# A change to a kernel

A Trainium2 kernel in raw Bass. Each change is traced through the code before it is run; then its result is given, and at the end why.

## The inputs

From the reference program:

~~~python
D_MODEL = 1024
BATCH = 1
SEQ = 256
DEPTH = 2
CHUNK = 64
N_META = 16
Q_BLOCK = 128
EPS = 1e-6
ROPE_THETA = 10000.0
RET_HEADS = 4
RET_QK_DIM = 128
RET_V_DIM = 128
RET_QK_W = RET_HEADS * RET_QK_DIM
RET_WIDTH = RET_HEADS * RET_V_DIM
MLA_HEADS = 4
MLA_NOPE = 128
MLA_ROPE = 64
MLA_V = 128
MLA_Q_RANK = 256
MLA_KV_RANK = 128
MLA_WIDTH = MLA_HEADS * MLA_V
MIX_WIDTH = RET_WIDTH + MLA_WIDTH
IN_SIZES = (RET_QK_W, RET_QK_W, RET_WIDTH, RET_WIDTH, MLA_Q_RANK, MLA_KV_RANK, MLA_ROPE)
D_IN = sum(IN_SIZES)
IN_SPLITS = tuple(int(s) for s in np.cumsum(IN_SIZES)[:-1])
D_FF = 3584
N_EXPERTS = 8
TOP_K = 2
N_DENSE = (DEPTH + 1) // 2
N_MOE = DEPTH // 2
kernel_name = "hybrid_retention_mla_moe_chunk_causal"
_drawn_inputs = setup_inputs
def setup_inputs(seed: int = 0) -> dict:
    key = jax.random.key(seed)
    ks = jax.random.split(key, 24)
    f32 = jnp.float32
    def nrm(k, shape, fan_in):
        return jax.random.normal(k, shape, f32) * (fan_in ** -0.5)
    def gain(k, shape):
        return 1.0 + 0.02 * jax.random.normal(k, shape, f32)
    return {
        "x": jax.random.normal(ks[0], (BATCH, SEQ, D_MODEL), f32),
        "meta_tokens": jax.random.normal(ks[1], (N_META, D_MODEL), f32),
        "attn_norm": gain(ks[2], (DEPTH, D_MODEL)),
        "w_in": nrm(ks[3], (DEPTH, D_MODEL, D_IN), D_MODEL),
        "q_norm": gain(ks[4], (DEPTH, MLA_Q_RANK)),
        "w_uq": nrm(ks[5], (DEPTH, MLA_Q_RANK, MLA_HEADS * (MLA_NOPE + MLA_ROPE)), MLA_Q_RANK),
        "kv_norm": gain(ks[6], (DEPTH, MLA_KV_RANK)),
        "w_ukv": nrm(ks[7], (DEPTH, MLA_KV_RANK, MLA_HEADS * (MLA_NOPE + MLA_V)), MLA_KV_RANK),
        "ret_out_gain": gain(ks[8], (DEPTH, RET_WIDTH)),
        "mla_out_gain": gain(ks[9], (DEPTH, MLA_WIDTH)),
        "w_out": nrm(ks[10], (DEPTH, MIX_WIDTH, D_MODEL), MIX_WIDTH),
        "ffn_norm": gain(ks[11], (DEPTH, D_MODEL)),
        "dense_w_gate": nrm(ks[12], (N_DENSE, D_MODEL, D_FF), D_MODEL),
        "dense_w_up": nrm(ks[13], (N_DENSE, D_MODEL, D_FF), D_MODEL),
        "dense_w_down": nrm(ks[14], (N_DENSE, D_FF, D_MODEL), D_FF),
        "router_w": nrm(ks[15], (N_MOE, D_MODEL, N_EXPERTS), D_MODEL),
        "moe_w_gate": nrm(ks[16], (N_MOE, N_EXPERTS, D_MODEL, D_FF), D_MODEL),
        "moe_w_up": nrm(ks[17], (N_MOE, N_EXPERTS, D_MODEL, D_FF), D_MODEL),
        "moe_w_down": nrm(ks[18], (N_MOE, N_EXPERTS, D_FF, D_MODEL), D_FF),
        "final_norm": gain(ks[19], (D_MODEL,)),
    }
def setup_inputs(seed=0):
    import zlib
    import numpy as np
    out = dict(_drawn_inputs(seed))
    spreads = {}
    factors = {'ret_out_gain': 4.641, 'final_norm': 8.163, 'q_norm': 3.572, 'ffn_norm': 3.396}
    for name, (base, spread) in spreads.items():
        noise = np.random.default_rng([zlib.crc32(name.encode()), seed]).standard_normal(out[name].shape)
        drawn = base * np.exp(spread * noise) if base else spread * noise
        out[name] = __import__('jax').numpy.asarray(drawn.astype(out[name].dtype))
    for name, factor in factors.items():
        out[name] = (out[name] * factor).astype(out[name].dtype)
    return out
~~~

## The kernel

This version passes the check below. Parts that the changes do not touch are left out, as marked.

~~~python
from contextlib import ExitStack
import numpy as np
import concourse.bass as bass
from concourse import mybir
F32 = mybir.dt.float32
F32R = mybir.dt.float32r
I32 = mybir.dt.int32
ALU = mybir.AluOpType
ACT = mybir.ActivationFunctionType
AX = mybir.AxisListType
P = 128
D = 1024
DK = D // P
META = 16
FRAMES = 256
L = META + FRAMES
CHUNK = 64
EPS = 1e-6
HEADS = 4
QR, KVR = 256, 128
ROPE = 64
SCALE = (P + ROPE) ** -0.5
DFF = 3584
EXPERTS = 8
CAP = 128
BIG = 1e30
SCRATCH = 13632
GAIN_AT = 10144
UNIT = 2048
SLOTS = 6
HSLOTS = 3
MOE_SLOTS = SLOTS + 1
AHEAD = HSLOTS - 1
UQ_COLS, UKV_COLS = 1536, 1024
DECAY, MASK = 384, 416
T1_COLS, T2_COLS = HEADS * DECAY + MASK, HEADS * L
ATTN_UNITS = 18
CHUNKS = DFF // 256
FFN_UNITS = 3 * CHUNKS
DENSE_AT = ATTN_UNITS
ATTN1_AT = ATTN_UNITS + FFN_UNITS
MOE_AT = 2 * ATTN_UNITS + FFN_UNITS
N_UNITS = MOE_AT + EXPERTS * FFN_UNITS
MOE_CHUNKS = DFF // 512
ROUNDS = FRAMES // CAP
PASSES = ROUNDS * EXPERTS
SLOT_COLS = PASSES + 1
U_UQ, U_UKV, U_RV, U_RG, U_T1, U_T2, U_WO = 6, 7, 8, 10, 12, 13, 14
G_ATTN, G_FFN, G_RET, G_MLA, G_Q, G_KV, G_COLS = 0, 16, 32, 40, 48, 52, 54
C_COS, C_SIN, C_COS64, C_SIN64 = 0, L, 2 * L, 3 * L
C_ID = 4 * L
C_TRI, C_IOTA = C_ID + P, C_ID + 2 * P
C_LOW = C_IOTA + CAP
C_PACK = C_LOW + EXPERTS * EXPERTS
C_ROW = C_PACK + 7 * P // 4
C_COLS = C_ROW + HEADS * P
TILES = [(META, P), (META + P, P), (0, META)]
OUTS = (["ckv", "kpe", "cq0", "cq1", "q0", "sckv", "scq", "q1", "q2", "q3", "k0", "k1", "k2", "k3",
         "qn0", "qn1", "qpe0", "qn2", "qpe1", "qn3", "kn0", "kn1", "kn2", "kn3", "v0", "v1", "v2",
         "rT0", "rT1", "rT2", "rT3", "rv0", "rv1", "rv2", "g0", "yM0", "g1", "yM1", "g2", "yM2", "yM3", "yR0", "sM", "yR1", "yR2", "bM0", "bM1", "bM2", "bM3",
         "yR3", "g3", "sR", "bR0", "bR1", "bR2", "bR3"])
N_OUTS = len(OUTS)
GROUPS = [(0, 4), (4, 6), (6, 7), (7, 8)]
ROPES = ["kpe", "q0", "q1", "q2", "q3", "k0", "k1", "k2", "k3", "qpe0", "qpe1"]
N_ROPES = len(ROPES)
DIRECT = (U_UQ, U_UKV, U_T1, U_T2)
def ffn_order():
    order = [("g", 0), ("u", 0)]
    for c in range(1, CHUNKS):
        order += [("g", c), ("u", c), ("d", c - 1)]
    return order + [("d", CHUNKS - 1)]
def moe_order():
    order = [(kind, 0, i) for kind in "gu" for i in range(2)]
    for c in range(1, MOE_CHUNKS):
        order += [(kind, c, i) for kind in "gu" for i in range(2)] + [("d", c - 1, i) for i in range(2)]
    return order + [("d", MOE_CHUNKS - 1, i) for i in range(2)]
FFN_ORDER = ffn_order()
FFN_POS = {key: n for n, key in enumerate(FFN_ORDER)}
MOE_ORDER = moe_order()
def is_direct(n):
    return (n - (ATTN1_AT if n >= ATTN1_AT else 0)) in DIRECT
SPLIT_OF = {}
DIRECT_OF = {}
for _n in range(MOE_AT):
    _t = DIRECT_OF if is_direct(_n) else SPLIT_OF
    _t[_n] = len(_t)
MOE_SPLIT = len(SPLIT_OF)
UNIT_OF = {v: k for k, v in SPLIT_OF.items()} | {MOE_SPLIT + n: MOE_AT + n for n in range(AHEAD)}
def build(nc, stream, h0, gains, router_w, fnorm, consts, out):
    with ExitStack() as ctx:
        def sb(name, shape, dt=F32):
            return ctx.enter_context(nc.sbuf_tensor(name, shape, dt))
        def sem(name):
            return ctx.enter_context(nc.semaphore(name))
        ring = sb("ring", [P, SLOTS, UNIT])
        w_hi = sb("w_hi", [P, HSLOTS, UNIT], F32R)
        w_lo = sb("w_lo", [P, HSLOTS, UNIT], F32R)
        hT = sb("hT", [P, DK, L])
# ... lines 99 to 102 left out
        half_a, half_b, half_c = [
            [parts[:, a:a + 4 * L].rearrange("p (k t) -> p k t", k=4) for a in (at, at + 4 * L)] for at in (0, 8 * L, 16 * L)]
        ad = parts[:, 16 * L:24 * L].rearrange("p (b f t) -> p b f t", b=4, f=2)
        ad_hi, ad_lo = [ad[:, 0], ad[:, 1]], [ad[:, 2], ad[:, 3]]
# ... lines 107 to 128 left out
        hn_rows = nc.dram_tensor("hn_rows", (FRAMES, D), F32).ap()
        acc_rows = nc.dram_tensor("acc_rows", (FRAMES + CAP, D), F32).ap()
        slot_rows = nc.dram_tensor("slot_rows", (P * SLOT_COLS, 2), I32).ap()
        at = [0]
        def carve(n):
            a = scratch[:, at[0]:at[0] + n]
            at[0] += n
            assert at[0] <= SCRATCH, at[0]
            return a
        def carve3(a, b):
            return carve(a * b).rearrange("p (a b) -> p a b", a=a)
        qT, kT, rg = carve3(HEADS, L), carve3(HEADS, L), carve3(HEADS, L)
        qn, kn = carve3(HEADS, L), carve3(HEADS, L)
        rv, vm = carve3(3, 512), carve3(3, 512)
        qpe, kpe, ckv, cq = carve3(2, L), carve(L), carve(L), carve3(2, L)
        raw = carve3(3, L)
        turned = rg[:, 0:3, :]
        rot = carve(L)
        std = carve3(HEADS, L)
        STx, STy = carve3(2, DECAY), carve3(2, L)
        at[0] = 0
        a_dense, sil_dense = carve3(2, L), carve3(2, L)
        at[0] = 0
        acc = carve3(2, D)
        hn_tok = carve3(2, D)
        sil_moe, a_moe = carve(512), carve(512)
        ye = carve(D)
        G = carve3(2, CAP)
        GWT = carve(FRAMES)
# ... lines 158 to 168 left out
        dev_tok = carve3(2, 4)
        assert at[0] <= GAIN_AT
        gain_row = scratch[:, GAIN_AT:GAIN_AT + D]
        x_rows = scratch[:, GAIN_AT + D:GAIN_AT + 2 * D]
# ... lines 173 to 177 left out
        bank = [ctx.enter_context(nc.psum_tensor(f"bank{i}", [P, 512], F32)) for i in range(8)]
# ... lines 179 to 218 left out
        def col(c, n=P):
            return c_sb[:, c:c + n]
        ident, tri = col(C_ID), col(C_TRI)
        def gain(c):
            return g_sb[:, c:c + 1]
        def slot(unit):
            return ring[:, unit % SLOTS, :]
        def moe_slot(m):
            s = m % MOE_SLOTS
            return ring[:, s, :] if s < SLOTS else hT[:, :, :].rearrange("p k t -> p (k t)")[:, 0:UNIT]
        def moe_arrivals(m):
            s = m % MOE_SLOTS
            return 16 * ((MOE_AT // SLOTS if s < SLOTS else 0) + m // MOE_SLOTS + 1)
        def arrived(eng, unit):
            eng.wait_ge(slot_in[unit % SLOTS], 16 * (unit // SLOTS + 1))
        def split(eng, unit):
            n = SPLIT_OF[unit]
            eng.wait_ge(split_lo, n + 1)
            return w_hi[:, n % HSLOTS, :], w_lo[:, n % HSLOTS, :]
        def base_of(layer):
            return 0 if layer == 0 else ATTN1_AT
        def o_(name, layer):
            return layer * N_OUTS + OUTS.index(name)
        def norm_bank(n):
            return bank[(7, 4, 7)[n]]
        def row(n, k):
            h = rows_in_halves[n][k // 4]
            return h[0][:, k % 4, :], h[1][:, k % 4, :]
        def row_gain(n, k):
            return gain((G_ATTN if n % 2 == 0 else G_FFN) + DK * (n // 2) + k)
        def p_of(h):
            return sq[:, h * 2 * L:h * 2 * L + MASK + META]
        used_cols = {U_UQ: UQ_COLS, U_UKV: UKV_COLS, U_T1: T1_COLS, U_T2: T2_COLS}
        block = ctx.enter_context(nc.Block())
        @block.sync
        def _(sp):
            def load(n, cols=UNIT):
                if n >= SLOTS:
                    old = n - SLOTS
                    if is_direct(old):
                        sp.wait_ge(direct_used, DIRECT_OF[old] + 1)
                    else:
                        sp.wait_ge(split_lo, SPLIT_OF[old] + 1)
                sp.dma_start(ring[:, n % SLOTS, 0:cols], stream[n, :, 0:cols]).then_inc(slot_in[n % SLOTS], 16)
            sp.dma_start(g_sb[:, :], gains).then_inc(gains_in, 16)
            def load_rows(q):
                sp.dma_start(hT[:, 2 * q:2 * q + 2, :], h0[:, 2 * q:2 * q + 2, :]).then_inc(x_in[q], 16)
            def load_half(j):
                c = slice(j * UNIT // 2, (j + 1) * UNIT // 2)
                sp.dma_start(ring[:, 0, c], stream[0, :, c]).then_inc(slot_in[0] if j else first_in, 16)
# ... lines 269 to 278 left out
            for n in range(3, MOE_AT):
                b = n - ATTN1_AT if n >= ATTN1_AT else n
                load(n, used_cols.get(b, UNIT) if b < ATTN_UNITS else UNIT)
                if n == ATTN1_AT + U_T2:
                    sp.wait_ge(rope_done, 2 * N_ROPES)
                    sp.dma_start(gain_row, fnorm[:, 1, :]).then_inc(gain_in, 16)
            def load_round(r):
                with sp.Fori(0, EXPERTS) as e:
                    it = r * EXPERTS + e
                    for m in range(FFN_UNITS):
                        if m == SLOTS:
                            sp.wait_ge(tok_free, 4)
                        before = SLOTS if 2 <= m < SLOTS else MOE_SLOTS
                        sp.wait_ge(split_lo, it * FFN_UNITS + (MOE_SPLIT + m - before + 1))
                        sp.dma_start(moe_slot(m), stream[e * FFN_UNITS + (MOE_AT + m), :, :]).then_inc(slot_in[m % MOE_SLOTS], 16)
# ... lines 294 to 350 left out
            def rows_of(n):
                pool.indirect_dma_start(
                    out=x_rows, out_offset=None, in_=hn_rows,
                    in_offset=bass.IndirectOffsetOnAxis(ap=slot_sb[:, n, 0:1], axis=0),
                    bounds_check=FRAMES - 1, oob_is_err=False).then_inc(rows_in, 16)
            def add_rows(n):
                pool.indirect_dma_start(
                    out=acc_rows, out_offset=bass.IndirectOffsetOnAxis(ap=slot_sb[:, n, 0:1], axis=0),
                    in_=ye, in_offset=None, compute_op=ALU.add).then_inc(acc_out, 16)
            def passes(first):
                for n in range(first, first + EXPERTS):
                    pool.wait_ge(gt_done, 2 * n + 2)
                    rows_of(n + 1)
                    if n:
                        pool.wait_ge(ye_ready, n + 1)
                        add_rows(n - 1)
            def take_back(count):
                pool.wait_ge(acc_out, 32 + 16 * (count - 1))
                pool.dma_start(acc[:, :, :], acc_rows[0:FRAMES, :].rearrange("(t p) d -> p t d", t=2)).then_inc(acc_in, 16)
# ... lines 370 to 378 left out
        def _(pe):
            used_up = []
            def release(i, inc):
                if inc is not None:
                    i.then_inc(inc, 1)
                elif used_up:
                    i.then_inc(*used_up.pop(0))
                return i
            def mm(dst, lhsT, rhs, start, stop, inc=None):
                return release(nc.tensor.matmul(dst, lhsT, rhs, start=start, stop=stop), inc)
            def turn(dst, src, inc=None):
                n = src.shape[0]
                return release(nc.tensor.transpose(dst, src, ident[0:n, 0:n]), inc)
            def mm3(dst, sta, mov, start, stop, inc=None):
                mm(dst, sta[0], mov[0], start, False)
                mm(dst, sta[1], mov[0], False, False)
                mm(dst, sta[0], mov[1], False, stop, inc)
            def keep_clock(count, b=6):
                for _ in range(count):
                    mm(bank[b][:, 0:P], ones, ones, True, True)
            def square_sum(n):
                pe.wait_ge(sq_summed, n + 1)
                mm(norm_bank(n)[:, 0:L], ones, sq3[:, 3, :], True, True, ms_done)
            def attention(layer):
                u0 = base_of(layer)
                def rot_bank(name, cols=L):
                    o = o_(name, layer)
                    if o >= 4:
                        pe.wait_ge(out_free, o - 3)
                    return bank[o % 4][:, 0:cols]
                def proj(name, unit, half):
                    dst = rot_bank(name)
                    w = [x.rearrange("p (k c) -> p k c", k=DK)[:, :, half * P:(half + 1) * P] for x in split(pe, u0 + unit)]
                    for k in range(DK):
                        mm3(dst, [x[:, k, :] for x in w], row(2 * layer, k), k == 0, k == DK - 1,
                            out_done if k == DK - 1 else None)
                    if half:
                        used_up.append((w_used, 1))
# ... lines 417 to 431 left out
                def ones_sum(name, srcs):
                    dst = rot_bank(name)
                    for i, x in enumerate(srcs):
                        mm(dst, ones, x, i == 0, i == len(srcs) - 1, out_done if i == len(srcs) - 1 else None)
                def up_q(name):
                    tile = int(name[-1]) + (2 if name[1] == "n" else 0)
                    dst = rot_bank(name)
                    if name == "qn0":
                        arrived(pe, u0 + U_UQ)
                        pe.wait_ge(c_ready, 3 * layer + 3)
                    w = slot(u0 + U_UQ)[:, 0:UQ_COLS].rearrange("p (k c) -> p k c", k=2)
                    for k in range(2):
                        mm(dst, w[:, k, tile * P:(tile + 1) * P], cq[:, k, :], k == 0, k == 1, out_done if k else None)
                def tok_rows(src, t):
                    p0, n = TILES[t]
                    return src[:, p0:p0 + n]
# ... lines 448 to 470 left out
                def prob_transposes(h):
                    x, y = pair(h)
                    pe.wait_ge(p2_ready, HEADS * layer + h + 1)
                    p = p_of(h)
                    a, b, m = p[:, 0:META + P], p[:, META + P:MASK], p[0:META, MASK:MASK + META]
                    turn(x[:, 0:P], a[:, META:META + P])
                    turn(x[:, P:2 * P], b[:, META:META + P])
                    turn(x[:, 2 * P:3 * P], b[:, META + P:L])
                    turn(y[0:META, 0:META], m)
                    turn(y[0:META, META:META + P], a[:, 0:META])
                    turn(y[0:META, META + P:L], b[:, 0:META], pt_done)
                def retention_scores(h):
                    x, y = pair(HEADS + h)
                    mm(x[:, 0:2 * P], kT[:, h, META:META + P], qT[:, h, META:L], True, True)
                    mm(x[:, 2 * P:3 * P], kT[:, h, META + P:L], qT[:, h, META + P:L], True, True)
                    mm(y[0:META, 0:L], kT[:, h, 0:META], qT[:, h, :], True, True, rs_done)
                def weigh(name, u, vals):
                    h = u % HEADS
                    dst = rot_bank(name)
                    if u < HEADS:
                        pe.wait_ge(pt_free, HEADS * layer + h + 1)
                    else:
                        pe.wait_ge(decayed, HEADS * layer + h + 1)
                    if u == 0:
                        pe.wait_ge(out_free, o_("rv2", layer) + 1)
                    if u == 2 * HEADS - 1:
                        used_up.append((direct_used, 2))
                    c = slice(h * P, (h + 1) * P)
                    b = u % 2
                    mm(dst, vals[0:META, 2, c], STy[0:META, b, :], True, False)
                    mm(dst[:, META:L], vals[:, 0, c], STx[:, b, 0:2 * P], False, False)
                    mm(dst[:, META + P:L], vals[:, 1, c], STx[:, b, 2 * P:3 * P], False, True, out_done)
                def pack_sum(name, odd):
                    dst = rot_bank(name)
                    pe.wait_ge(out_free, o_("yR3" if odd else "yM3", layer) + 1)
                    for h in range(HEADS):
                        mm(dst, col(C_PACK + 96 - 32 * h), sq3[:, 2 * h + odd, :], h == 0, h == HEADS - 1,
                           out_done if h == HEADS - 1 else None)
                def spread(name):
                    odd, h = name[1] == "R", int(name[2])
                    dst = rot_bank(name)
                    pe.wait_ge(pack_ready, 2 * layer + odd + 1)
                    q = slice(32 * h, 32 * h + 32)
                    mm(dst, col(C_ROW + h * P)[q, :], sq3[q, 2 * odd, :], True, True, out_done)
                proj_first(("ckv", "kpe"))
                proj("cq0", 1, 0)
                square_sum(2 * layer)
                pe.wait_ge(const_in, 16)
                proj("cq1", 1, 1)
                proj("q0", 2, 0)
                pe.wait_ge(out_free, o_("cq1", layer) + 1)
                ones_sum("sckv", [sq3[:, 0, :]])
                ones_sum("scq", [sq3[:, 1, :], sq3[:, 2, :]])
                for r, name in enumerate(ROPES[2:9], start=1):
                    proj(name, 2 + r // 2, r % 2)
                for name in OUTS[OUTS.index("qn0"):OUTS.index("kn0")]:
                    up_q(name)
                used_up.append((direct_used, 1))
                arrived(pe, u0 + U_UKV)
                w = slot(u0 + U_UKV)
                for h in range(HEADS):
                    mm(rot_bank(f"kn{h}"), w[:, h * P:(h + 1) * P], ckv, True, True, out_done)
                for t in range(3):
                    dst = rot_bank(f"v{t}", 512)[0:TILES[t][1], :]
                    mm(dst, tok_rows(ckv, t), w[:, 512:1024], True, True, out_done)
                used_up.append((direct_used, 1))
                latent_scores(0)
                latent_scores(1)
                for h in range(HEADS):
                    proj(f"rT{h}", U_RV + h // 2, h % 2)
                    if h in (1, 2):
                        latent_scores(1 + h)
                prob_transposes(0)
                for t in range(3):
                    p0, rows = TILES[t]
                    dst = rot_bank(f"rv{t}", 512)
                    pe.wait_ge(out_free, o_("rT3", layer) + 1)
                    for h in range(HEADS):
                        turn(dst[0:rows, h * P:(h + 1) * P], std[:, h, p0:p0 + rows], out_done if h == HEADS - 1 else None)
                proj("g0", U_RG, 0)
                prob_transposes(1)
                weigh("yM0", 0, vm)
                proj("g1", U_RG, 1)
                prob_transposes(2)
                weigh("yM1", 1, vm)
                proj("g2", U_RG + 1, 0)
                prob_transposes(3)
                weigh("yM2", 2, vm)
                retention_scores(0)
                weigh("yM3", 3, vm)
                retention_scores(1)
                weigh("yR0", 4, rv)
                pack_sum("sM", 0)
                retention_scores(2)
                weigh("yR1", 5, rv)
                retention_scores(3)
                weigh("yR2", 6, rv)
                spread("bM0")
                spread("bM1")
                spread("bM2")
                spread("bM3")
                weigh("yR3", 7, rv)
                proj("g3", U_RG + 1, 1)
                pack_sum("sR", 1)
                def wo(d, heads, last):
                    w = [x.rearrange("p (k c) -> p k c", k=DK)[:, :, (d % 2) * P:(d % 2 + 1) * P]
                         for x in split(pe, u0 + U_WO + d // 2)]
                    for k in heads:
                        if d == 0 and k < HEADS:
                            pe.wait_ge(mix_ready, 5 * layer + 2 + k)
                        m = [x[:, k % 4, p0:L] for x in (ret_parts if k < HEADS else mla_parts)[layer]]
                        inc = wo_done if last and k == 3 else mla_read if (d, k) == (DK - 1, DK - 1) else None
                        mm3(bank[(d + 4) % 8][:, p0:L], [x[:, k, :] for x in w], m, k == 4, last and k == 3, inc)
                    if last and d % 2:
                        used_up.append((w_used, 1))
                p0 = 0 if layer == 0 else META
                latent, retained = range(4, 8), range(4)
                pe.wait_ge(decayed, HEADS * (layer + 1))
                pe.wait_ge(mix_ready, 5 * layer + 1)
                for d in range(3):
                    wo(d, latent, False)
                for h in range(HEADS):
                    spread(f"bR{h}")
                wo(3, latent, False)
                pe.wait_ge(out_free, (layer + 1) * N_OUTS)
                wo(4, latent, False)
                wo(5, latent, False)
                for d in range(6):
                    wo(d, retained, True)
                if layer == 0:
                    wo(6, latent, False)
                    wo(7, latent, False)
                    wo(6, retained, True)
                    wo(7, retained, True)
                else:
                    wo(6, [*latent, *retained], True)
                    tokens(0)
                    wo(7, [*latent, *retained], True)
                    tokens(1)
            def tokens(part):
                added = 8 + DK * CHUNKS
                k0, k1 = (0, 6) if part == 0 else (6, 8)
                if part == 0:
                    pe.wait_ge(rw_ready, 1)
                for k in range(k0, k1):
                    pe.wait_ge(h_added, added + k + 1)
                    if k == 0:
                        pe.wait_ge(h_added, added + 6)
                    for t in range(2):
                        p0 = TILES[t][0]
                        mm(bank[t][:, 0:EXPERTS], hT[:, k, p0:p0 + P], rw_gain[:, k, :],
                           k == 0, k == DK - 1, lg_done if t == 1 and k == DK - 1 else None)
                for t in range(2):
# ... lines 624 to 664 left out
            def routing():
                pe.wait_ge(sel_ready, 1)
                pe.wait_ge(h_added, 16 + DK * CHUNKS)
                b = bank[2]
                mm(b[:, 0:8], tri, sel[:, 0, :], True, True)
                mm(b[:, 8:16], ones, sel[:, 0, :], True, False)
                mm(b[:, 8:16], tri, sel[:, 1, :], False, True)
                mm(b[:, 16:24], ones, sel[:, 0, :], True, False)
                mm(b[:, 16:24], ones, sel[:, 1, :], False, True, pos_done)
            def gather_first():
                pe.wait_ge(tok_free, 4)
                pe.wait_ge(g_ready, 1)
                for d in range(DK):
                    if d % 4 == 0:
                        pe.wait_ge(tokhn_ready, 2 * (d // 4) + 2)
                    for t in range(2):
                        mm(bank[7 - d // 4][:, (d % 4) * CAP:(d % 4 + 1) * CAP], hn_tok[:, t, d * P:(d + 1) * P],
                           G[:, t, :], t == 0, t == 1, gt_done if d % 4 == 3 and t == 1 else None)
            def turn_rows(it):
                pe.wait_ge(rows_in, it * 16 + 16)
                for d in range(DK):
                    turn(bank[7 - d // 4][:, (d % 4) * CAP:(d % 4 + 1) * CAP], x_rows[:, d * P:(d + 1) * P],
                         gt_done if d % 4 == 3 else None)
# ... lines 688 to 698 left out
                def ready(key):
                    m = MOE_SPLIT + MOE_ORDER.index(key)
                    pe.wait_ge(split_lo, it * FFN_UNITS + (m + 1))
                    return w_hi[:, m % HSLOTS, :], w_lo[:, m % HSLOTS, :]
# ... lines 703 to 712 left out
                def turn_hidden(c):
                    pe.wait_ge(e_af, it * MOE_CHUNKS + c + 1)
                    for f in range(4):
                        turn(bank[6 if c < MOE_CHUNKS - 1 else 3][:, f * CAP:(f + 1) * CAP], a_moe[:, f * P:(f + 1) * P],
                             at_done if f == 3 else None)
# ... lines 718 to 759 left out
        def _(act):
            A = nc.scalar.activation
            def high(n):
                arrived(act, UNIT_OF[n])
                if n >= HSLOTS:
                    act.wait_ge(w_used, n - HSLOTS + 1)
                A(w_hi[:, n % HSLOTS, :], slot(UNIT_OF[n]), ACT.Copy).then_inc(split_hi, 1)
            def high_half(j):
                act.wait_ge(slot_in[0] if j else first_in, 16)
                c = slice(j * UNIT // 2, (j + 1) * UNIT // 2)
                A(w_hi[:, 0, c], ring[:, 0, c], ACT.Copy).then_inc(split_hi if j else first_hi, 1)
            def row_high(n, k):
                if n:
                    act.wait_ge(h_added, [0, 0, 8 + DK * (CHUNKS - 1)][n] + k + 1)
                elif k % 2 == 0:
                    act.wait_ge(x_in[k // 2], 16)
                if n == 1 and k == 4:
                    act.wait_ge(mla_read, 1)
                A(row(n, k)[0], hT[:, k, :], ACT.Copy, scale=row_gain(n, k)).then_inc(row_hi, 1)
            def row_square(k):
                A(sq3[:, k, :], hT[:, k, :], ACT.Square).then_inc(sq_ready, 1)
            def row_root(n):
                act.wait_ge(ms_done, n + 1)
                A(std[:, 3, :], norm_bank(n)[:, 0:L], ACT.Sqrt, bias=eps_sb[:, 0:1], scale=1.0 / D).then_inc(std_ready, 1)
# ... lines 784 to 798 left out
            def attention(layer):
                def src(name, rows=P, cols=L):
                    o = o_(name, layer)
                    act.wait_ge(out_done, o + 1)
                    return bank[o % 4][0:rows, 0:cols]
                b = SPLIT_OF[base_of(layer)]
                def keep(name, dst, rows=P, cols=L):
                    A(dst, src(name, rows, cols), ACT.Copy).then_inc(out_free, 1)
                def keep_square(name, dst, sq_dst):
                    s = src(name)
                    A(dst, s, ACT.Copy)
                    A(sq_dst, s, ACT.Square).then_inc(out_free, 1)
                def mean(name, dst, n):
                    A(dst, src(name), ACT.Copy, scale=1.0 / n).then_inc(out_free, 1)
                def root(name, dst, n):
                    A(dst, src(name), ACT.Sqrt, bias=eps_sb[:, 0:1], scale=1.0 / n).then_inc(out_free, 1)
# ... lines 815 to 825 left out
                def exps(h):
                    act.wait_ge(p1_ready, HEADS * layer + h + 1)
                    p = p_of(h)
                    for t, (rows, c0, c1) in enumerate([(P, 0, META + P), (P, META + P, MASK), (META, MASK, MASK + META)]):
                        x = A(p[0:rows, c0:c1], p[0:rows, c0:c1], ACT.Exp, bias=nmx[0:rows, h, t:t + 1], scale=SCALE,
                              accum_out=sums[0:rows, h, t:t + 1])
                    x.then_inc(exp_done, 1)
                def tables(h):
                    act.wait_ge(pt_done, HEADS * layer + h + 1)
                    x, y = bank[4 + 2 * (h % 2)], bank[5 + 2 * (h % 2)]
                    A(STx[:, h % 2, :], x[:, 0:3 * P], ACT.Copy)
                    A(STy[0:META, h % 2, :], y[0:META, 0:L], ACT.Copy).then_inc(pt_free, 1)
# ... lines 838 to 876 left out
                for name in OUTS[OUTS.index("g0"):]:
                    h = int(name[-1]) if name[-1].isdigit() else 0
                    if name[0] == "g":
                        keep(name, rg[:, h, :])
                        if h == 0:
                            tables(0)
# ... lines 883 to 900 left out
                    elif name == "sR":
                        high(b + 12)
                        act.wait_ge(rg_scaled, 2 * layer + 2)
                        A(rg[:, :, :], rg[:, :, :], ACT.Silu).then_inc(silu_g, 1)
                for h in range(HEADS):
                    act.wait_ge(mixf_ready, 5 * layer + 2 + h)
# ... lines 907 to 919 left out
                def copy(n):
                    part, t = n // 2, n % 2
                    A(acc[:, t, part * 512:(part + 1) * 512], bank[4 + n][:, :], ACT.Copy).then_inc(tok_free, 1)
                def square(n):
                    part, t = n // 2, n % 2
                    act.wait_ge(tok_done, n + 1)
                    A(sq[:, n * 512:(n + 1) * 512], bank[4 + n][:, :], ACT.Square,
                      accum_out=dev_tok[:, t, part:part + 1]).then_inc(tok_square, 1)
# ... lines 928 to 937 left out
            def scatter_copy(it):
                act.wait_ge(w_used, it * FFN_UNITS + MOE_SPLIT)
                act.wait_ge(acc_out, it * 16 + 16)
                A(ye[:, 0:512], bank[4][:, :], ACT.Copy, scale=slot_gate[:, it, :])
                A(ye[:, 512:1024], bank[5][:, :], ACT.Copy, scale=slot_gate[:, it, :]).then_inc(ye_ready, 1)
            def take(n):
                for j in range(2):
                    act.wait_ge(gt_done, n * 2 + j + 1)
                    A(x_hi[:, 4 * j:4 * j + 4, :], bank[7 - j][:, :].rearrange("p (a b) -> p a b", a=4), ACT.Copy).then_inc(e_xhi, 1)
            def expert(it):
                def high_of(m):
                    n = MOE_SPLIT + m
                    act.wait_ge(slot_in[m % MOE_SLOTS], it * (16 * FFN_UNITS // MOE_SLOTS) + moe_arrivals(m))
                    act.wait_ge(w_used, it * FFN_UNITS + (n - HSLOTS + 1))
                    A(w_hi[:, n % HSLOTS, :], moe_slot(m), ACT.Copy).then_inc(split_hi, 1)
                def hidden(c):
                    act.wait_ge(at_done, it * MOE_CHUNKS + c + 1)
                    A(ae_hi[c % 2], bank[6 if c < MOE_CHUNKS - 1 else 3][:, :], ACT.Copy).then_inc(e_ahi, 1)
# ... lines 956 to 1013 left out
        def _(dve):
            V = nc.vector
            chain = [0]
            def link(ins, inc=None):
                if inc is not None:
                    ins.then_inc(inc, 1)
                    dve.wait_ge(inc, 1)
                    return
                chain[0] += 1
                ins.then_inc(link_sem, 1)
                dve.wait_ge(link_sem, chain[0])
            def low(n):
                dve.wait_ge(split_hi, n + 1)
                V.tensor_tensor(w_lo[:, n % HSLOTS, :], slot(UNIT_OF[n]), w_hi[:, n % HSLOTS, :].bitcast(F32),
                                ALU.subtract).then_inc(split_lo, 1)
            def low_half(j):
                dve.wait_ge(split_hi if j else first_hi, 1)
                c = slice(j * UNIT // 2, (j + 1) * UNIT // 2)
                V.tensor_tensor(w_lo[:, 0, c], ring[:, 0, c], w_hi[:, 0, c].bitcast(F32),
                                ALU.subtract).then_inc(split_lo if j else first_lo, 1)
            def row_low(n, k):
                dve.wait_ge(row_hi, n * DK + k + 1)
                high_part, low_part = row(n, k)
                V.scalar_tensor_tensor(out=low_part, in0=hT[:, k, :], scalar=row_gain(n, k), in1=high_part.bitcast(F32),
                                       op0=ALU.mult, op1=ALU.subtract).then_inc(row_ready, 1)
            def sum_squares(n):
                dve.wait_ge(sq_ready, n * DK + DK)
                link(V.tensor_tensor(sq3[:, 0:4, :], sq3[:, 0:4, :], sq3[:, 4:8, :], ALU.add))
                link(V.tensor_tensor(sq3[:, 2:4, :], sq3[:, 0:2, :], sq3[:, 2:4, :], ALU.add))
                V.tensor_tensor(sq3[:, 3, :], sq3[:, 2, :], sq3[:, 3, :], ALU.add).then_inc(sq_summed, 1)
            def row_scale(n):
                dve.wait_ge(std_ready, n + 1)
                link(V.reciprocal(r_row[:, :], std[:, 3, :]))
            def attention(layer):
                u0 = base_of(layer)
                b = SPLIT_OF[u0]
                def rope(r):
                    name = ROPES[r]
                    if name == "kpe":
                        dst = kpe
                    elif name.startswith("qpe"):
                        dst = qpe[:, int(name[3]), :]
                    else:
                        dst = (qT if name[0] == "q" else kT)[:, int(name[1]), :]
                    cos, sin = (col(C_COS64, L), col(C_SIN64, L)) if "pe" in name else (cos_r[:, :], sin_r[:, :])
                    dve.wait_ge(out_free, o_(name, layer) + 1)
                    V.tensor_tensor(dst, raw[:, r % 3, :], cos, ALU.mult).then_inc(link_sem, 1)
                    chain[0] += 1
                    if layer or r:
                        dve.wait_ge(rope_done, layer * N_ROPES + r)
                    V.tensor_tensor(rot, turned[:, r % 3, :], sin, ALU.mult).then_inc(rot_ready, 1)
                    dve.wait_ge(link_sem, chain[0])
                    dve.wait_ge(rot_ready, layer * N_ROPES + r + 1)
                    if name == "kpe":
                        link(V.tensor_tensor(dst, dst, rot, ALU.add))
                        V.tensor_tensor(dst, dst, r_row[:, :], ALU.mult).then_inc(rope_done, 1)
                    else:
                        V.tensor_tensor(dst, dst, rot, ALU.add).then_inc(rope_done, 1)
                def latent_norm():
                    dve.wait_ge(mean_rooted, layer + 1)
                    link(V.reciprocal(std[:, 0:2, :], std[:, 0:2, :]))
                    for x, g, s in [(ckv, G_KV + layer, 0), (cq[:, 0, :], G_Q + 2 * layer, 1), (cq[:, 1, :], G_Q + 2 * layer + 1, 1)]:
                        V.scalar_tensor_tensor(out=x, in0=x, scalar=gain(g), in1=std[:, s, :],
                                               op0=ALU.mult, op1=ALU.mult).then_inc(c_ready, 1)
                def mask_max(h):
                    dve.wait_ge(sc_done, HEADS * layer + h + 1)
                    ps, p = bank[6 + h % 2], p_of(h)
                    mask = slot(u0 + U_T1)[:, HEADS * DECAY:HEADS * DECAY + MASK]
                    link(V.tensor_tensor(p[:, 0:MASK], ps[:, 0:MASK], mask, ALU.add))
                    V.tensor_copy(p[0:META, MASK:MASK + META], ps[0:META, MASK:MASK + META]).then_inc(sc_free, 1)
                    dve.wait_ge(sc_free, HEADS * layer + h + 1)
                    for t, (rows, c0, c1) in enumerate([(P, 0, META + P), (P, META + P, MASK), (META, MASK, MASK + META)]):
                        link(V.tensor_reduce(nmx[0:rows, h, t:t + 1], p[0:rows, c0:c1], axis=AX.X, op=ALU.max))
                    V.tensor_scalar(nmx[:, h, :], nmx[:, h, :], -SCALE, None, ALU.mult).then_inc(p1_ready, 1)
                def normalise(h):
                    dve.wait_ge(exp_done, HEADS * layer + h + 1)
                    link(V.reciprocal(sums[:, h, :], sums[:, h, :]))
                    p = p_of(h)
                    for t, (rows, c0, c1) in enumerate([(P, 0, META + P), (P, META + P, MASK), (META, MASK, MASK + META)]):
                        x = V.tensor_scalar(p[0:rows, c0:c1], p[0:rows, c0:c1], sums[0:rows, h, t:t + 1], None, ALU.mult)
                    x.then_inc(p2_ready, 1)
                def decay(h):
                    dve.wait_ge(rs_done, HEADS * layer + h + 1)
                    s = h % 2
                    t1, t2 = slot(u0 + U_T1), slot(u0 + U_T2)
                    V.tensor_tensor(STx[:, s, :], bank[4 + 2 * s][:, 0:3 * P], t1[:, h * DECAY:(h + 1) * DECAY], ALU.mult)
                    V.tensor_tensor(STy[0:META, s, :], bank[5 + 2 * s][0:META, 0:L], t2[0:META, h * L:(h + 1) * L],
                                    ALU.mult).then_inc(decayed, 1)
                def rest(j):
                    dve.wait_ge(mix_hi, 5 * layer + j + 1)
                    if j == 0:
                        (high_part, dst), full = mla_parts[layer], qn[:, :, :]
                    else:
                        (high_part, dst), full = [x[:, j - 1, :] for x in ret_parts[layer]], qT[:, j - 1, :]
                    V.tensor_tensor(dst, full, high_part.bitcast(F32), ALU.subtract).then_inc(mix_ready, 1)
                dve.wait_ge(const_in, 16)
                row_scale(2 * layer)
                V.tensor_tensor(cos_r[:, :], col(C_COS, L), r_row[:, :], ALU.mult)
                link(V.tensor_tensor(sin_r[:, :], col(C_SIN, L), r_row[:, :], ALU.mult))
                rope(0)
                low(b + 3)
                low(b + 4)
                rope(1)
                dve.wait_ge(eps_ready, layer + 1)
                dve.wait_ge(out_free, o_("scq", layer) + 1)
                V.tensor_tensor(std[:, 0:2, :], std[:, 0:2, :], std[:, 2:3, :].to_broadcast([P, 2, L]), ALU.add).then_inc(mean_ready, 1)
                low(b + 5)
                latent_norm()
                rope(2)
                rope(3)
                low(b + 6)
                rope(4)
                V.tensor_tensor(cos_r[:, :], cos_r[:, :], r_row[:, :], ALU.mult)
                link(V.tensor_tensor(sin_r[:, :], sin_r[:, :], r_row[:, :], ALU.mult))
                rope(5)
                low(b + 7)
                rope(6)
                rope(7)
                for r in range(8, N_ROPES):
                    rope(r)
                low(b + 8)
                dve.wait_ge(ones_set, 4)
                arrived(dve, u0 + U_T1)
                for h in range(HEADS - 1):
                    mask_max(h)
                normalise(0)
                mask_max(HEADS - 1)
                for h in range(1, HEADS):
                    normalise(h)
                low(b + 9)
                low(b + 10)
                low(b + 11)
                arrived(dve, u0 + U_T2)
                decay(0)
                decay(1)
                dve.wait_ge(out_free, o_("sM", layer) + 1)
                V.reciprocal(sq3[:, 0, :], sq3[:, 0, :]).then_inc(pack_ready, 1)
                decay(2)
                decay(3)
                dve.wait_ge(out_free, o_("g2", layer) + 1)
                V.tensor_tensor(rg[:, 0:3, :], rg[:, 0:3, :], r_row[:, :].unsqueeze(1).to_broadcast([P, 3, L]),
                                ALU.mult).then_inc(rg_scaled, 1)
                for h in range(HEADS):
                    m = qn[:, h, :]
                    dve.wait_ge(out_free, o_(f"bM{h}", layer) + 1)
                    x = V.scalar_tensor_tensor(out=m, in0=m, scalar=gain(G_MLA + 4 * layer + h), in1=std[:, h, :],
                                               op0=ALU.mult, op1=ALU.mult)
                x.then_inc(mixf_ready, 1)
                rest(0)
                dve.wait_ge(out_free, o_("g3", layer) + 1)
                V.tensor_tensor(rg[:, 3, :], rg[:, 3, :], r_row[:, :], ALU.mult).then_inc(rg_scaled, 1)
                dve.wait_ge(out_free, o_("sR", layer) + 1)
                V.reciprocal(sq3[:, 2, :], sq3[:, 2, :]).then_inc(pack_ready, 1)
                low(b + 12)
                dve.wait_ge(silu_g, layer + 1)
                for h in range(HEADS):
                    m = qT[:, h, :]
                    x = V.scalar_tensor_tensor(out=m, in0=m, scalar=gain(G_RET + 4 * layer + h), in1=rg[:, h, :],
                                               op0=ALU.mult, op1=ALU.mult)
                link(x)
                for h in range(HEADS):
                    dve.wait_ge(out_free, o_(f"bR{h}", layer) + 1)
                    V.tensor_tensor(qT[:, h, :], qT[:, h, :], std[:, h, :], ALU.mult).then_inc(mixf_ready, 1)
                    if h:
                        rest(h)
                rest(HEADS)
                p0 = 0 if layer == 0 else META
                for d in range(DK):
                    if layer == 0 and d == 6:
                        row_low(1, 3)
                        row_low(1, 4)
                    dve.wait_ge(wo_done, DK * layer + d + 1)
                    V.tensor_tensor(hT[:, d, p0:L], hT[:, d, p0:L], bank[(d + 4) % 8][:, p0:L], ALU.add).then_inc(h_added, 1)
                    if layer == 0 and 2 <= d < 5:
                        row_low(1, d - 2)
                    elif layer == 0 and d == 6:
                        row_low(1, 5)
                    if d in (2, 4) or (d == 6 and layer == 1):
                        low(b + 12 + d // 2)
                if layer == 0:
                    row_low(1, 6)
                    row_low(1, 7)
                    low(b + 15)
                    sum_squares(1)
            def dense():
                def add(c, ds):
                    for d in ds:
                        dve.wait_ge(d_done, c * DK + d + 1)
                        if d == 0:
                            dve.wait_ge(h_added, 8 + c * DK)
                        V.tensor_tensor(hT[:, d, :], hT[:, d, :], bank[4 + d % 4][:, 0:L], ALU.add).then_inc(h_added, 1)
                for m, (kind, c) in enumerate(FFN_ORDER):
# ... lines 1206 to 1224 left out
                    if m < FFN_UNITS - 2:
                        low(n)
                for d in range(DK):
                    add(CHUNKS - 1, (d,))
# ... lines 1229 to 1231 left out
            def routing():
                E = EXPERTS
# ... lines 1234 to 1238 left out
                lb = logit.unsqueeze(3).to_broadcast([P, 2, E, E])
                low = col(C_LOW, E * E).rearrange("p (a b) -> p a b", a=E).unsqueeze(1).to_broadcast([P, 2, E, E])
                ca, cb = [x.rearrange("p (t a) b -> p t a b", t=2) for x in (cmp_a, cmp_b)]
                V.tensor_tensor(ca, la, lb, ALU.is_gt)
                link(V.tensor_tensor(cb, la, lb, ALU.is_equal))
                link(V.tensor_tensor(cb, cb, low, ALU.mult))
                link(V.tensor_tensor(ca, ca, cb, ALU.add))
                link(V.tensor_reduce(rank, ca, axis=AX.X, op=ALU.add))
# ... lines 1247 to 1292 left out
            def take(n):
                for j in range(2):
                    dve.wait_ge(e_xhi, n * 2 + j + 1)
                    d = slice(4 * j, 4 * j + 4)
                    x = V.tensor_tensor(x_lo[:, d, :], bank[7 - j][:, :].rearrange("p (a b) -> p a b", a=4),
                                        x_hi[:, d, :].bitcast(F32), ALU.subtract)
                x.then_inc(xg_ready, 1)
            def add_out(j):
                dve.wait_ge(sc_out, j + 1)
                t, half = j // 2, j % 2
                a = acc[:, t, half * 512:(half + 1) * 512]
                V.tensor_tensor(a, a, bank[j][:, :], ALU.add).then_inc(acc_added, 1)
            def expert(it):
                def low_of(m):
                    n = MOE_SPLIT + m
                    dve.wait_ge(split_hi, it * FFN_UNITS + (n + 1))
                    V.tensor_tensor(w_lo[:, n % HSLOTS, :], moe_slot(m), w_hi[:, n % HSLOTS, :].bitcast(F32),
                                    ALU.subtract).then_inc(split_lo, 1)
                def hidden(c):
                    dve.wait_ge(e_ahi, it * MOE_CHUNKS + c + 1)
                    V.tensor_tensor(ae_lo[c % 2], bank[6 if c < MOE_CHUNKS - 1 else 3][:, :], ae_hi[c % 2].bitcast(F32),
                                    ALU.subtract).then_inc(e_a, 1)
# ... lines 1315 to 1330 left out
            for k in range(DK):
                if k == 4:
                    low_half(1)
                row_low(0, k)
            low(1)
            sum_squares(0)
            low(2)
            attention(0)
            row_scale(1)
            low(SPLIT_OF[DENSE_AT] + 2)
            dense()
            low(SPLIT_OF[ATTN1_AT] + 1)
            sum_squares(2)
            low(SPLIT_OF[ATTN1_AT] + 2)
            attention(1)
            routing()
# ... lines 1347 to 1368 left out
def _tables():
    f = np.float32
    pos = np.arange(L, dtype=f)
    def angles(dim):
        inv = f(10000.0) ** (-np.arange(0, dim, 2, dtype=f) / f(dim))
        ang = (pos[:, None] * inv[None, :]).astype(f)
        return np.cos(ang).astype(f).T, np.sin(ang).astype(f).T
    c = np.zeros((P, C_COLS), f)
    cos, sin = angles(P)
    c[:, C_COS:C_COS + L], c[:, C_SIN:C_SIN + L] = np.tile(cos, (2, 1)), np.concatenate([-sin, sin])
    cos, sin = angles(ROPE)
    c[:, C_COS64:C_COS64 + L], c[:, C_SIN64:C_SIN64 + L] = np.tile(cos, (4, 1)), np.tile(np.concatenate([-sin, sin]), (2, 1))
    c[:, C_ID:C_ID + P] = np.eye(P)
    c[:, C_TRI:C_TRI + P] = np.triu(np.ones((P, P)), 1)
    c[:, C_IOTA:C_IOTA + CAP] = np.arange(CAP)
    c[:, C_LOW:C_PACK] = np.tril(np.ones((EXPERTS, EXPERTS)), -1).ravel()
    c[:, C_PACK + 96:C_PACK + P] = 1.0
    for h in range(HEADS):
        c[32 * h, C_ROW + h * P:C_ROW + (h + 1) * P] = 1.0
    gamma = np.log1p(-np.exp2(-5.0 - np.arange(HEADS, dtype=np.float64)))
    t1, t2 = np.zeros((P, T1_COLS), f), np.zeros((P, T2_COLS), f)
    j = np.arange(P)
    i = np.arange(2 * P)
    allowed = i[None, :] // CHUNK >= j[:, None] // CHUNK
    for h in range(HEADS):
        w = np.exp(gamma[h] * np.abs(i[None, :] - j[:, None])) * allowed * P ** -0.5
        t1[:, h * DECAY:h * DECAY + 2 * P] = w
        t1[:, h * DECAY + 2 * P:(h + 1) * DECAY] = w[:, :P]
        a = np.arange(L)
        t2[:META, h * L:(h + 1) * L] = np.exp(gamma[h] * np.abs(a[None, :] - np.arange(META)[:, None])) * P ** -0.5
    block = np.where(j[:, None] // CHUNK >= j[None, :] // CHUNK, 0.0, -BIG)
    m = t1[:, HEADS * DECAY:]
    m[:, META:META + P] = block
    m[:, META + P + META + P:] = block
    return c, t1, t2
def kernel(**inputs):
    import numpy as _np
    import concourse.bacc as _bacc
    from concourse import mybir as _mybir
    from concourse.bass_utils import run_bass_kernel_spmd as _run
    x = {k: _np.asarray(v) for k, v in inputs.items()}
    consts, t1, t2 = _tables()
    units = _np.zeros((N_UNITS, P, UNIT), _np.float32)
    def cols(w):
        return w.reshape(DK, P, 256).transpose(1, 0, 2).reshape(P, UNIT)
    for layer in range(2):
        at = 0 if layer == 0 else ATTN1_AT
        rq, rk, rv, rg, cq, ckv, kr = _np.split(x["w_in"][layer], [512, 1024, 1536, 2048, 2304, 2432], axis=1)
        units[at] = cols(_np.concatenate([ckv, kr, kr], axis=1))
        units[at + 1] = cols(cq)
        for i in range(2):
            units[at + 2 + i] = cols(rq[:, 256 * i:256 * (i + 1)])
            units[at + 4 + i] = cols(rk[:, 256 * i:256 * (i + 1)])
            units[at + U_RV + i] = cols(rv[:, 256 * i:256 * (i + 1)])
            units[at + U_RG + i] = cols(rg[:, 256 * i:256 * (i + 1)])
        uq = x["w_uq"][layer].reshape(QR, HEADS, P + ROPE)
        uq = _np.concatenate([uq[:, :, P:].reshape(QR, HEADS * ROPE), uq[:, :, :P].reshape(QR, HEADS * P)], axis=1)
        units[at + U_UQ, :, :UQ_COLS] = uq.reshape(2, P, 768).transpose(1, 0, 2).reshape(P, UQ_COLS)
        ukv = x["w_ukv"][layer].reshape(KVR, HEADS, 2, P).transpose(0, 2, 1, 3)
        units[at + U_UKV, :, :UKV_COLS] = ukv.reshape(KVR, UKV_COLS)
        units[at + U_T1, :, :T1_COLS], units[at + U_T2, :, :T2_COLS] = t1, t2
        for i in range(4):
            units[at + U_WO + i] = cols(x["w_out"][layer][:, 256 * i:256 * (i + 1)])
    def ffn(at, gate, up, down):
        for n, (kind, c) in enumerate(FFN_ORDER):
            if kind == "d":
                units[at + n] = down[256 * c:256 * (c + 1)].reshape(2, P, D).transpose(1, 0, 2).reshape(P, UNIT)
            else:
                units[at + n] = cols((gate if kind == "g" else up)[:, 256 * c:256 * (c + 1)])
    ffn(DENSE_AT, x["dense_w_gate"][0], x["dense_w_up"][0], x["dense_w_down"][0])
    for e in range(EXPERTS):
        for n, (kind, c, i) in enumerate(MOE_ORDER):
            if kind == "d":
                w = x["moe_w_down"][0, e][512 * c + 256 * i:512 * c + 256 * (i + 1)].reshape(2, P, D)
            else:
                w = x["moe_w_gate" if kind == "g" else "moe_w_up"][0, e][512 * i:512 * (i + 1), 512 * c:512 * (c + 1)].reshape(4, P, 512)
            units[MOE_AT + e * FFN_UNITS + n] = w.transpose(1, 0, 2).reshape(P, UNIT)
    def lanes(v):
        return v.reshape(-1, P).T
    gains = _np.concatenate([lanes(x[n]) for n in ("attn_norm", "ffn_norm", "ret_out_gain", "mla_out_gain", "q_norm", "kv_norm")], axis=1)
    h0 = _np.concatenate([x["meta_tokens"], x["x"][0]], axis=0).T.reshape(DK, P, L).transpose(1, 0, 2)
    arrays = {
        "stream": units, "h0": h0, "gains": gains,
        "router_w": x["router_w"][0].reshape(DK, P, EXPERTS).transpose(1, 0, 2),
        "fnorm": _np.broadcast_to(_np.stack([x["final_norm"], x["ffn_norm"][1]]), (P, 2, D)), "consts": consts,
    }
    arrays = {k: _np.ascontiguousarray(v) for k, v in arrays.items()}
    nc = _bacc.Bacc("TRN2", target_bir_lowering=False, num_devices=1)
    args = [nc.dram_tensor(k, v.shape, _mybir.dt.float32, kind="ExternalInput").ap() for k, v in arrays.items()]
    args.append(nc.dram_tensor("out", (FRAMES, D), _mybir.dt.float32, kind="ExternalOutput").ap())
    build(nc, *args)
    r = _run(nc, [arrays], core_ids=[0])
    return _np.asarray(r.results[0]["out"]).reshape(1, FRAMES, D)
~~~

## The check

Each version is built for the chip and then run in the instruction-level simulator with its race detector on. The run must end, and the outputs must be finite and agree with the reference within bounds. A version can fail by a data race, a semaphore race, a deadlock, NaN or inf, wrong values, a read of memory that it has not written, or a refusal by the build. The simulator fills memory that was never written with NaN and refuses most reads of bytes that still belong to an earlier tile.

## Change 1, to the kernel above

~~~diff
--- before.py
+++ after.py
@@ -45,7 +45,7 @@
 ROUNDS = FRAMES // CAP
 PASSES = ROUNDS * EXPERTS
 SLOT_COLS = PASSES + 1
-U_UQ, U_UKV, U_RV, U_RG, U_T1, U_T2, U_WO = 6, 7, 8, 10, 12, 13, 14
+U_UQ, U_UKV, U_T1, U_RV, U_RG, U_T2, U_WO = 6, 7, 8, 9, 11, 13, 14
 G_ATTN, G_FFN, G_RET, G_MLA, G_Q, G_KV, G_COLS = 0, 16, 32, 40, 48, 52, 54
 C_COS, C_SIN, C_COS64, C_SIN64 = 0, L, 2 * L, 3 * L
 C_ID = 4 * L
@@ -1131,11 +1131,12 @@
                 rope(7)
                 for r in range(8, N_ROPES):
                     rope(r)
-                low(b + 8)
                 dve.wait_ge(ones_set, 4)
                 arrived(dve, u0 + U_T1)
                 for h in range(HEADS - 1):
                     mask_max(h)
+                    if h == 1:
+                        low(b + 8)
                 normalise(0)
                 mask_max(HEADS - 1)
                 for h in range(1, HEADS):
~~~

### Trace

1. Hunk one renumbers units: `U_T1` 12→8, `U_RV` 8→9, `U_RG` 10→11; `U_T2`=13 and `U_WO`=14 stay. It touches `DIRECT`, `DIRECT_OF`, `SPLIT_OF`, `UNIT_OF`, `used_cols`, ring slots (`unit % SLOTS`), `slot_in` and `direct_used`. Hunk two moves `low(b + 8)` on VectorE from before `mask_max(0)` to after `mask_max(1)`; it touches `w_lo`, `split_hi` and `split_lo`.

2. Do the split numbers still match the constants in `low(b + k)`? In layer 0, `DIRECT` = (6, 7, 8, 13). Split units are 0–5, 9, 10, 11, 12, 14, 15, 16, 17, numbered 0–13. RV keeps 6 and 7, RG keeps 8 and 9, WO keeps 10–13. `DIRECT_OF` keeps 6→0, 7→1, T1→2, T2→3. The host writes through the same names (`units[at + U_T1, :, :T1_COLS]`, `units[at + U_RV + i]`), so the contents follow the numbers. This closes.

3. Ring slots. T1 moves from slot 0 to slot 2, RV to slots 3 and 4, RG to 5 and 0; T2 is in slot 1. WO units 14–17 are in slots 2, 3, 4, 5. Unit 14 therefore now replaces unit 8, which is T1.

4. Do the early loads still arrive? Load 8 waits `split_lo` 3 (old unit 2). Load 9 waits 4, load 10 waits 5 and load 11 waits 6. On VectorE `low(b+3)`, `low(b+4)` and `low(b+5)` precede `low(b+6)`, which needs unit 9, and `low(b+7)`, which needs unit 10. Load 12 waits `direct_used` 1 and load 13 waits 2; both come from the entries appended after `up_q` and after the `v` products, attached to later matmuls with no increment of their own. Some of those are in `latent_scores`, whose body is left out, but the thresholds on slots 0 and 1 are the same as before. These loads show no cycle.

5. Does the moved `low(b + 8)` block? It waits `split_hi` 9, so unit 11 must be copied by ScalarE; load 11 needs only `split_lo` 6. `mask_max(2)` follows it and needs `latent_scores(2)`, issued after `rT1`, which uses split 6. Nothing there requires split 8 first; `g0` uses it later. ScalarE's issue place of `high(b+8)` is left out. The printed dependencies show no cycle here.

6. When is T1's slot released? `load` for n=14 has old=8, and `is_direct(8)` is now true, so SP executes `sp.wait_ge(direct_used, DIRECT_OF[old] + 1)`, a wait for 3. The two earlier entries bring the semaphore to 2. The next printed entry is in `weigh`: `if u == 2 * HEADS - 1: used_up.append((direct_used, 2))`. It is attached to the first matmul of `weigh("yR3", 7, rv)`, taking the count to 4. So load 14 is held until that matmul completes.

7. What does that matmul need? For u=7, h=3, `pe.wait_ge(decayed, HEADS * layer + h + 1)` waits for 4 in layer 0. The fourth `decayed` increment comes from `decay(3)` on VectorE.

8. What precedes `decay(3)` there? The order after the `normalise` loop is `low(b + 9)`, `low(b + 10)`, `low(b + 11)`, `arrived(dve, u0 + U_T2)`, `decay(0)`. `low(10)` does `dve.wait_ge(split_hi, 11)`. The eleventh increment belongs to `high(10)`, whose first act is `arrived(act, UNIT_OF[10])`: unit 14, `slot_in[2]` ≥ 48. Units 2, 8 and 14 supply 16 each, so 48 requires load 14.

9. Could another increment open the circle? `split_hi` reaches 10 from splits 0–9 (`high_half(1)` supplies the one for split 0). `high(10)` cannot issue without unit 14. `slot_in[2]` stands at 32. On `direct_used`, the printed attention entries total 1+1+2=4 per layer, exactly the four direct units, so they leave no spare increment. The VectorE wait is explicit and in that engine's program, so `decay` cannot move ahead of it.

10. Did the old layout have this edge? There unit 14 replaced unit 8 = RV0, waiting for `split_lo` 7, met by `low(b+6)` long before. T1 was replaced only by unit 18, after retention. The edge is new.

11. Weighing. The moved `low(b + 8)` and the renumbering are consistent. The certain fault is a circle in layer 0: load 14 on SP waits for `yR3`'s matmul, that for `decay(3)`, that follows `low(10)`, that waits for `high(10)`, that waits for load 14. It contains no timing choice, and no output is stored before it. The forecast is a hang.

Verdict before the run: it deadlocks (chance of passing: 2 in 100).

### Result

The version deadlocked.

~~~text
DeadlockException: Deadlock detected!
simulate(): machine quiescent with 31 timeline(s) still parked — deadlock:
  Core 0: SP waits for PE, PE waits for ACT, ACT waits for SP.
  The program has branches, so an instruction said to be still to come may never run.
  Core 0: SP is stuck at I-83 (DMACopy, kernel.py:262): direct_used (Sem107) is 2 and must be >= 3. PE I-1961 (Matmult, kernel.py:388) would add 2, but comes 45 instructions after I-1902, where PE is stuck; 3 more instructions would add to it.
  Core 0: PE is stuck at I-1902 (Matmult, kernel.py:388): pt_free (Sem161) is 2 and m
~~~

## Trying a fix

Step 6 found it: SP's `direct_used` is 2, must be >= 3, for load 14; PE's pending +2 is `yR3`'s. PE's cut `pt_free` line, at 2, likely shows `tables(2)` behind `high(b + 10)`. T1 at 10 is the earliest place whose replacement, split `b + 12`, follows `decay(3)`.

~~~diff
--- before.py
+++ after.py
@@ -46,5 +46,5 @@
 PASSES = ROUNDS * EXPERTS
 SLOT_COLS = PASSES + 1
-U_UQ, U_UKV, U_T1, U_RV, U_RG, U_T2, U_WO = 6, 7, 8, 9, 11, 13, 14
+U_UQ, U_UKV, U_RV, U_T1, U_RG, U_T2, U_WO = 6, 7, 8, 10, 11, 13, 14
 G_ATTN, G_FFN, G_RET, G_MLA, G_Q, G_KV, G_COLS = 0, 16, 32, 40, 48, 52, 54
 C_COS, C_SIN, C_COS64, C_SIN64 = 0, L, 2 * L, 3 * L
~~~

Unit 14 now replaces RV0 and needs `split_lo` 7. Unit 16 replaces T1, and its `high(b + 12)` stands at `sR`, after `yR3` gives the count. Split numbers and `direct_used` totals stay. T1 still loads before both RG units and the moved `low(b + 8)` stays. The risk is RG1 in slot 0 before the expert loads, whose wait is likely in left-out lines; it must already cover T2's last use, which follows `low(b + 9)`. Chance of passing: 88 in 100.

The patched version passed the check.

The run confirms that the load order was the fault and that the moved `low(b + 8)` is sound. The patch cures the cycle: unit 16 now evicts T1, and unit 14 evicts RV0. It gives up part of the change, since T1 moves up by two places, not four, and follows both RV units. The placing of `tables(2)` and the cover for RG1's slot are guesses at left-out lines. The patched version was not run on a chip.

## Why change 1 failed

The deciding rule comes from the code: a wait whose increment lies behind itself never ends. In the kernel before the change layer 0's T1 at 12 was replaced only by unit 18, after retention, so a release as late as `weigh("yR3", 7, rv)` held back nothing that retention needed. These are the program's own semaphores, so a chip would hang too (not run).

The trace in hindsight. The forecast was right, and steps 6 to 9 hold. The trace closed its circle through `decay(3)` and `low(10)`, a real printed dependency; the message reports a shorter one, in which PE is parked before `yR3` and VectorE is not named. Step 4 left `latent_scores` open, and the count of 2 settles that both earlier direct releases fired. Step 5 left the place of `high(b+8)` open; the patched version keeps `low(b + 8)` after `mask_max(1)` and passes, so that move did no damage.

To carry over. When units of a slot ring are renumbered, recompute which unit each load evicts and follow that unit's release: a slot released late must not be taken by a unit that is needed before the release, nor by one whose load stands, on the same in-order engine, ahead of the load of such a unit.
